# A change to a kernel

A Trainium2 kernel in Tile. Each change is traced through the code before it is run; then its result is given, and at the end why.

## The inputs

From the reference program:

~~~python
D_MODEL = 1024
BATCH = 1
SEQ = 256
DEPTH = 2
GRID_W = 64
CTX_LEN = 256
BRANCH_W = 256
HEAD_DIM = 64
N_BRANCHES = 4
N_MOD = 6
RWKV_HEADS = BRANCH_W // HEAD_DIM
RWKV_DECAY_LORA = 64
RWKV_A_LORA = 64
RWKV_G_LORA = 128
RWKV_COLS = 3 * BRANCH_W + RWKV_DECAY_LORA + RWKV_A_LORA + RWKV_G_LORA
RWKV_SPLITS = (BRANCH_W, 2 * BRANCH_W, 3 * BRANCH_W,
               3 * BRANCH_W + RWKV_DECAY_LORA, 3 * BRANCH_W + RWKV_DECAY_LORA + RWKV_A_LORA)
RWKV_GN_EPS = 64e-5
HYENA_COLS = 3 * BRANCH_W
HYENA_EMB = 33
HYENA_FILTER_HIDDEN = 64
HYENA_FAST_DECAY = 0.3
HYENA_SLOW_DECAY = 1.5
HYENA_TARGET = 1e-2
SCONV_COLS = 3 * BRANCH_W
ATTN_Q_HEADS = BRANCH_W // HEAD_DIM
ATTN_KV_HEADS = 2
Q_W = ATTN_Q_HEADS * HEAD_DIM
KV_W = ATTN_KV_HEADS * HEAD_DIM
ATTN_COLS = Q_W + 2 * KV_W
Q_BLOCK = 128
ROPE_THETA = 10000.0
RMS_EPS = 1e-6
GATE_COLS = N_BRANCHES * D_MODEL
OFF_HYENA = RWKV_COLS
OFF_SCONV = OFF_HYENA + HYENA_COLS
OFF_ATTN = OFF_SCONV + SCONV_COLS
TOP_K = 2
~~~

The reference program's inputs, by name, type and shape:

~~~text
x: float32 [1, 256, 1024]
c: float32 [1, 1024]
ctx: float32 [1, 256, 1024]
c_ctx: float32 [1024]
ada_w: float32 [2, 1024, 6144]
ada_b: float32 [2, 6144]
w_in: float32 [2, 1024, 7168]
rwkv_mu: float32 [2, 1024]
rwkv_w0: float32 [2, 2, 256]
rwkv_w_up: float32 [2, 2, 64, 256]
rwkv_a0: float32 [2, 2, 256]
rwkv_a_up: float32 [2, 2, 64, 256]
rwkv_g_up: float32 [2, 128, 256]
rwkv_k_k: float32 [2, 256]
rwkv_k_a: float32 [2, 256]
rwkv_r_k: float32 [2, 256]
rwkv_lnx_g: float32 [2, 256]
rwkv_lnx_b: float32 [2, 256]
hyena_conv: float32 [2, 3, 768]
hyena_w1: float32 [2, 33, 64]
hyena_b1: float32 [2, 64]
hyena_freq1: float32 [2, 64]
hyena_w2: float32 [2, 64, 64]
hyena_b2: float32 [2, 64]
hyena_freq2: float32 [2, 64]
hyena_w3: float32 [2, 64, 512]
hyena_skip: float32 [2, 256]
sconv_w: float32 [2, 3, 256]
attn_q_norm: float32 [2, 64]
attn_k_norm: float32 [2, 64]
w_branch: float32 [2, 4, 256, 1024]
w_out: float32 [2, 1024, 1024]
ln1_g: float32 [2, 1024]
ln1_b: float32 [2, 1024]
ln2_g: float32 [2, 1024]
ln2_b: float32 [2, 1024]
router_w: float32 [1024, 16]
router_bias: float32 [16]
exp_w1: float32 [2, 16, 1024, 512]
exp_w3: float32 [2, 16, 1024, 512]
exp_w2: float32 [2, 16, 512, 1024]
~~~

## The kernel

This version passes the check below. Parts that the changes do not touch are left out, as marked.

~~~python
import math
from contextlib import ExitStack
import numpy as np
import concourse.bass as bass
import concourse.tile as tile
from concourse import mybir
from concourse.bass import ds
from concourse._compat import with_exitstack
F32 = mybir.dt.float32
F32R = mybir.dt.float32r
I32 = mybir.dt.int32
U8 = mybir.dt.uint8
AF = mybir.ActivationFunctionType
OP = mybir.AluOpType
AX = mybir.AxisListType
D = 1024
# ... lines 17 to 20 left out
DE = 512
IN_COLS = 7168
ALPHA = (2 * DEPTH) ** 0.25
LN_EPS = 1e-6
GN_EPS = 64e-5
RMS_EPS = 1e-6
# ... lines 27 to 38 stand in the diff
        sizes = {0} | {q + 128 * k + 1 for q in set(room[p:]) for k in range(most // 128) if q + 128 * k < most}
        new = {}
        for (top, left), n in best.items():
            for v in sizes:
                if v <= min(top, left):
                    key = (most if p < 2 else v, left - v)
                    new[key] = max(new.get(key, 0), n + max(0, -(-(v - r) // 128)))
        best = new
    return max(best.values())
for _l in range(DEPTH):
    assert most_left(ROOM[_l], (4 - 2 * _l) * T, (2 - _l) * T) <= NOV[_l]
_CO = {}
def host_constants():
    f = np.float32
    cols = {}
    ident = np.eye(128, dtype=f)
    cols["ident"] = ident
# ... lines 56 to 61 left out
    cols["hones"] = hones
    i = np.arange(128)
    cols["tri"] = (i[:, None] < i[None, :]).astype(f)
    cols["ones"] = np.ones((128, 128), f)
# ... lines 66 to 69 left out
    cols["swap"] = sw
    half = 32
    inv = 10000.0 ** (-np.arange(0, half, 2, dtype=np.float64) / half)
    tt = np.arange(T)
    rows, colz = tt // 64, tt % 64
    ang = np.concatenate([rows[:, None] * inv, colz[:, None] * inv], -1)
    angc = np.repeat(ang, 2, axis=1).T
    angc = np.concatenate([angc, angc], 0)
    cols["cos"] = np.cos(angc).astype(f)
    cols["sin"] = np.sin(angc).astype(f)
# ... lines 80 to 82 left out
    cols["cT"] = cm.T.reshape(2, 128, 256).transpose(1, 0, 2).reshape(128, 512).astype(f)
    cols["sT"] = (-sm).T.reshape(2, 128, 256).transpose(1, 0, 2).reshape(128, 512).astype(f)
    cols["ci"] = (cm / 256).reshape(2, 128, 256).transpose(1, 0, 2).reshape(128, 512).astype(f)
    cols["si"] = (-sm / 256).reshape(2, 128, 256).transpose(1, 0, 2).reshape(128, 512).astype(f)
    t01 = np.linspace(0.0, 1.0, T, dtype=f)
    deltas = np.abs(np.linspace(math.log(1e-2) / 1.5, math.log(1e-2) / 0.3, C, dtype=f))
    win = np.exp(-t01[:, None].astype(np.float64) * deltas[None, :].astype(np.float64))
    cols["win"] = win.reshape(2, 128, 256).transpose(1, 0, 2).reshape(128, 512).astype(f)
    wpos = 2.0 * math.pi * np.arange(T, dtype=f)[:, None] / T
    fb = np.linspace(1e-4, 15, 16, dtype=f)[None, :]
    arg = (fb * wpos).astype(f).astype(np.float64)
# ... lines 94 to 96 left out
    cols["zT"] = zt
    cols["pr4"] = np.broadcast_to((4 - np.arange(4)).astype(f), (128, 4))
    cols["pr16"] = np.broadcast_to((16 - np.arange(16)).astype(f), (128, 16))
    cols["iota16"] = np.broadcast_to(np.arange(16).astype(f), (128, 16))
    e = np.zeros((128, 8, 32), f)
    for p in range(128):
        for c in range(8):
            e[p, c, p % 32 // 8 * 8 + c] = 1
    cols["iota"] = np.broadcast_to(np.arange(1, 129).astype(f), (128, 128))
    cols["lead"] = np.broadcast_to((np.array([2e5, 1e5] + [0] * 14) + 15 - np.arange(16)).astype(f), (128, 16))
# ... lines 107 to 113 stand in the diff
        off, parts = 0, []
        for k, v in cols.items():
            if pick(k):
                _CO[k] = (off, v.shape[1])
                off += v.shape[1]
                parts.append(np.asarray(v, f))
        blocks.append(np.ascontiguousarray(np.concatenate(parts, 1)))
# ... lines 121 to 128 left out
    return blocks[0], blocks[1], np.ascontiguousarray(np.concatenate(parts, 1).astype(f))
# ... lines 130 to 133 left out
def backbone(ctx: ExitStack, tc: tile.TileContext, a: dict, out: bass.AP, dbg=None):
    nc = tc.nc
    PE, ACT, DVE, POOL, SP = nc.tensor, nc.scalar, nc.vector, nc.gpsimd, nc.sync
# ... lines 137 to 139 left out
    dr = ctx.enter_context(tc.tile_pool(name="dr", bufs=1, space=bass.MemoryType.DRAM))
    ps = ctx.enter_context(tc.tile_pool(name="ps", bufs=1, space=PSUM))
    cnt = [0]
    def nm(s):
        cnt[0] += 1
        return f"{s}_{cnt[0]}"
    def wt(tag, shape, dt=F32, bufs=1):
        return wk.tile(shape, dt, tag=tag, name=nm(tag), bufs=bufs)
# ... lines 148 to 151 left out
    class Cut:
        def __init__(self, t):
            self.t, self.o = t, 0
        def __call__(self, n, parts=128):
            o = self.o
            self.o += n
            assert self.o <= self.t.shape[1]
# ... lines 159 to 169 left out
    def dump(name, ap):
        if dbg is not None and name in dbg:
# ... lines 172 to 187 left out
    PR = {}
# ... lines 189 to 192 left out
    def params():
# ... lines 194 to 197 left out
        for name, per in (("rwkv_mu", 8), ("rwkv_w0", 4), ("rwkv_a0", 4), ("rwkv_k_k", 2), ("rwkv_k_a", 2),
                          ("rwkv_r_k", 2), ("hyena_conv", 18), ("sconv_w", 6)):
            n = 2 * per
            SP.dma_start(prow[r0:r0 + n, :], rows_ap(a[name], 0, [[128, n], [1, 128]]))
            PR[name] = (r0, per)
            r0 += n
        for name in ("attn_q_norm", "attn_k_norm"):
            for hh in range(2):
                POOL.dma_start(prow[r0:r0 + 2, hh * 64:hh * 64 + 64], rows_ap(a[name], 0, [[64, 2], [1, 64]]))
# ... lines 207 to 212 left out
        assert r0 <= 128
        return prow
    def params_end(prow):
# ... lines 216 to 218 left out
        DVE.tensor_scalar(pd, pc, 0.5, None, op0=OP.mult)
        assert PR["rwkv_mu"] == (0, 8)
# ... lines 221 to 223 left out
    def col(name, l, j, t=pc):
        r, per = PR[name]
        i = r + l * per + j
# ... lines 227 to 238 left out
    def rsqrt(dst, x, n, add, tag="ln", scale=1.0):
        v = wt(f"rsq_v_{tag}", [128, 24 if tag == "at" else 4], bufs=1 if tag == "at" else 2)[:, :n]
# ... lines 241 to 244 left out
        if n <= 4:
            return POOL.tensor_tensor(dst, v, mhalf[:, :n], op=OP.pow).ins
        h = wt(f"rsq_h_{tag}", [128, 24 if tag == "at" else 4], I32, bufs=1 if tag == "at" else 2)[:, :n]
        DVE.tensor_scalar(h, v.bitcast(I32), 1, None, op0=OP.logical_shift_right)
        y = wt(f"rsq_y_{tag}", [128, 24 if tag == "at" else 4], I32, bufs=1 if tag == "at" else 2)[:, :n]
        DVE.tensor_scalar(y, h, -1.0, float(0x5F3759DF), op0=OP.mult, op1=OP.add)
        yf = y.bitcast(F32)
        t = wt(f"rsq_t_{tag}", [128, 24 if tag == "at" else 4], bufs=1 if tag == "at" else 2)[:, :n]
# ... lines 253 to 257 left out
    def split(src, hi, lo):
        first = ACT.activation(hi, src, AF.Copy)
        DVE.tensor_tensor(lo, src, hi.bitcast(F32), op=OP.subtract)
        return first.ins
# ... lines 262 to 283 left out
        PE.matmul(o, lh, rh, start=start, stop=False)
        PE.matmul(o, ll, rh, start=False, stop=False)
        PE.matmul(o, lh, rl, start=False, stop=stop)
# ... lines 287 to 290 left out
        return unit(tag, bufs=2 if tag == "ring" else 1)
# ... lines 292 to 298 left out
    def ada_steps(l, g):
        st = {}
        def fetch(k):
            st[k] = load(a["ada_w"], l * D * 6144 + k * 6144 + 2048 * g, [[8 * 6144, 128], [1, 2048]])
        def step(k):
            if k not in st:
                fetch(k)
# ... lines 306 to 309 left out
            for q in range(4):
                PE.matmul(po[32 * q:32 * q + 32, :], csf[:, 2 * k:2 * k + 32], t[:, 512 * q:512 * q + 512],
                          start=(k == 0), stop=(k == 7), skip_group_check=True)
# ... lines 313 to 329 left out
        if l == 0 and g == 0:
            for k in range(8):
                fetch(k)
        return [lambda k=k: step(k) for k in range(8)]
    pend = []
    def pump(n):
        for _ in range(min(n, len(pend))):
# ... lines 337 to 358 left out
    after = [None]
    def bn_part(st, x, h):
        DVE.bn_stats(st[:, h, :], x[:, 512 * h:512 * h + 512])
    def moments(dst, x, st=None, total=None):
        ag = wt("ln_ag", [128, 3], bufs=4)
        rs = wt("ln_rs", [128, 1], bufs=4)
        if total is None:
            if st is None:
# ... lines 367 to 373 left out
        ACT.activation(dst, x, AF.Square, bias=ag[:, 0:1], accum_out=ag[:, 1:2])
        after[0] = rsqrt(rs, ag[:, 1:2], 1, LN_EPS, scale=1.0 / D)
# ... lines 376 to 379 left out
        ACT.activation(dst, x, AF.Identity, scale=rs, bias=ag[:, 2:3])
    last = {}
    def go(eng, f, behind=None):
        with ExitStack() as st:
            if behind is not None:
                st.enter_context(tc.issue_after(behind))
            r = f()
        last[eng] = r.ins
        return r
    def spread(room, x, total, between):
# ... lines 390 to 392 left out
        go(ACT, lambda: ACT.activation(room, x, AF.Square, bias=ag[:, 0:1], accum_out=ag[:, 1:2]))
        if between is not None:
# ... lines 395 to 398 left out
    def ln_plain(dst, x, on_act, total=None):
# ... lines 400 to 404 left out
    def norm(dst, x, g, b, quick, mo, total=None):
# ... lines 406 to 415 left out
    def load_x(l, tiles):
        us = {}
        for i in tiles:
# ... lines 419 to 423 left out
    def sin_of(dst, x, k):
# ... lines 425 to 427 left out
        c2 = float((np.array([2 * math.pi - c1], np.float32).view(np.uint32) & np.uint32(0xFFFFF000)).view(np.float32)[0])
# ... lines 429 to 433 left out
    def hyena_filter(l):
        A, B = Cut(unit("R7")), Cut(unit("R8"))
# ... lines 436 to 438 left out
        w3, w1, w2, sk, kx = A(512, 64), A(64, 33), A(64, 64), A(256, 1), A(256, 64)
        q.dma_start(w1, a["hyena_w1"][l])
        q.dma_start(w2, a["hyena_w2"][l])
        q.dma_start(w3, a["hyena_w3"][l])
# ... lines 443 to 449 left out
        for j, (w, b, f) in enumerate(((w1, "hyena_b1", "hyena_freq1"), (w2, "hyena_b2", "hyena_freq2"))):
# ... lines 451 to 454 left out
        for tq in range(2):
            q = rps()
            PE.matmul(q, hd[:, tq * 128:tq * 128 + 128], w3, start=True, stop=True)
# ... lines 458 to 476 left out
    def build_hT(l, late=None):
        A = [unit("R9"), unit("TZ")]
        XT = [unit(t).rearrange("p (k c) -> p k c", c=512) for t in (("R0", "R1") if late else ("R4", "R8"))]
        hh, hl = [], []
        def parts():
            hh.extend(big("hA"))
            hl.extend(big("hB"))
        def modulate(k2, tp, src):
            ts_ = slice(tp * 256, tp * 256 + 256)
            m = MCOL[l]
            for j in range(2):
                k = 2 * k2 + j
                x, h, lo = XT[k // 4][:, k % 4, ts_], hh[k // 4][:, k % 4, ts_], hl[k // 4][:, k % 4, ts_]
                c1, c0 = m[:, tp, 1, k:k + 1], m[:, tp, 0, k:k + 1]
# ... lines 491 to 527 left out
    def build_hT1(arrive, second, third, ups):
        A = [unit("R9"), unit("TZ")]
        XT = [unit(t).rearrange("p (k c) -> p k c", c=512) for t in ("R4", "R8")]
        hh, hl = big("hA"), big("hB")
# ... lines 532 to 541 left out
        def modulate(tp, k2):
# ... lines 543 to 548 left out
            for j in range(2):
# ... lines 550 to 552 left out
                c1, c0 = m[:, tp, 1, k:k + 1], m[:, tp, 0, k:k + 1]
# ... lines 554 to 588 left out
        for c0, c1 in zip((n0,) + cuts, cuts + (512,)):
# ... lines 590 to 599 left out
        ACT.activation(dst, src, AF.Copy, scale=col("rwkv_mu", l, blk, pe))
# ... lines 601 to 616 left out
    def rwkv(l, hT, ctx_out):
# ... lines 618 to 675 left out
        def finish():
# ... lines 677 to 679 left out
            for g in range(t0 // 128, 4):
# ... lines 681 to 688 left out
                for h in range(4):
                    hs = slice(h * 64, h * 64 + 64)
# ... lines 691 to 693 left out
                for h in range(4):
                    hs = slice(h * 64, h * 64 + 64)
# ... lines 696 to 709 left out
    def rwkv_pair(l, s, b, emit, kTb, rTb, V, Y, wad, wa, bon, N8, TZ, FZ):
# ... lines 711 to 714 left out
        F = Cut(unit("R4"))
        kkr, kkd, at, lw = F(256), F(256), F(256), F(256)
# ... lines 717 to 723 left out
        hl = slice(2 * b, 2 * b + 2)
        ACT.activation(kkr, k_, AF.Copy, scale=col("rwkv_k_k", l, b))
        ACT.activation(at, k_, AF.Square, scale=col("rwkv_k_k", l, b))
# ... lines 727 to 784 left out
        qs = [rps(), rps()]
# ... lines 786 to 836 left out
        for lev in (levs if True else levs[1:]):
# ... lines 838 to 841 left out
            xs = wt("XS", [128, 8, 64])
            ACT.activation(xs.rearrange("p a b -> p (a b)"), q, AF.Copy)
            for u4 in range(2):
                q = rps()
                for j in range(4):
                    m = 4 * u4 + j
                    for hp in heads:
                        PE.matmul(q[hp, j * 128:j * 128 + 64], xs[hp, m, :], TZ[hp, m, 0, :], start=True, stop=True)
                    for hp in heads:
                        PE.matmul(q[hp, j * 128 + 64:j * 128 + 128], TZ[hp, m, 0, :], xs[hp, m, :],
# ... lines 852 to 859 left out
        xs = wt("XS", [128, 8, 64])
        ACT.activation(xs[lo_], q[lo_].rearrange("p (m t) -> p m t", m=8), AF.Copy)
# ... lines 862 to 865 left out
        for m in range(4):
            PE.matmul(q[lo_, m * 64:m * 64 + 64], TZ[lo_, m, 0, :], xs[lo_, m, :], start=True, stop=True)
        for m in range(4, 8):
            PE.matmul(q[hi_, m * 64 - 256:m * 64 - 192], xs[lo_, m, :], TZ[lo_, m, 0, :], start=True, stop=True)
        ACT.activation(FZ[lo_, 0:4, hi_], q[lo_, :256].rearrange("p (m t) -> p m t", m=4), AF.Copy)
        ACT.activation(FZ[hi_, 4:8, lo_], q[hi_, :256].rearrange("p (m t) -> p m t", m=4), AF.Copy)
        yield
        bs = slice(b * 128, b * 128 + 128)
        for step in range(2):
            for d in range(2):
# ... lines 876 to 879 left out
                gs = slice(g * 128, g * 128 + 128)
# ... lines 881 to 885 left out
                for q, hp in zip(qh, heads):
# ... lines 887 to 890 left out
                for q, hp in zip(qh, heads):
                    if emit:
                        PE.matmul(q[:, 256:384], be[hp, gs], ar[hp, g, 1, :], start=True, stop=True)
                for h, q in enumerate(qh):
# ... lines 895 to 907 left out
                for h in range(2):
                    PE.matmul(q[:, h * 64:h * 64 + 64], am[:, h, :128], Vg[:, h * 64:h * 64 + 64],
                              start=(first or h == 0), stop=first, skip_group_check=True)
                if not first:
                    PE.matmul(q[:, :128], ar[:, g, 0, :], S, start=False, stop=True, skip_group_check=True)
# ... lines 913 to 915 left out
                for h in range(2):
                    hv = slice(h * 64, h * 64 + 64)
                    PE.matmul(q[:, hv], FZ[:, 4 * d + 2 * g + h, :], R[:, hv], start=True, stop=True)
                W = wt("Wn", [128, 128], bufs=2)
                ACT.activation(W, q[:, :128], AF.Copy)
                if update:
# ... lines 922 to 927 left out
                    PE.matmul(q[:, :128], kb[:, 1, :], W, start=False, stop=True)
                if emit:
                    q2 = rps()
                    if not first:
                        PE.matmul(q2[:, :128], ar[:, g, 1, :], S, start=True, stop=False, skip_group_check=True)
                    for h in range(2):
                        hv = slice(h * 64, h * 64 + 64)
                        PE.matmul(q2[:, hv], am[:, h, 128:256], Vg[:, hv], start=first, stop=False,
                                  skip_group_check=True)
                        PE.matmul(q2[:, hv], am[:, h, 256:], W[:, hv], start=False, stop=True, skip_group_check=True)
# ... lines 938 to 949 left out
    def hyena(l, block, n0, kf):
        W_ = 512 - n0
        streams = range(W_ // 256)
        A = Cut(unit("R7"))
        yT = wt("y1", [128, 1024]).rearrange("p (b t) -> p b t", b=2)
        x0 = [A(W_) for _ in range(2)]
        uu = [A(512) for _ in range(2)]
# ... lines 957 to 982 left out
        for s in streams:
# ... lines 984 to 998 left out
            for b in range(2):
                for i, (m, mat, jb) in enumerate(((0, "ci", 0), (0, "ci", 1), (1, "si", 0), (1, "si", 1))):
# ... lines 1001 to 1008 left out
    def sconv(l, block, n0):
        W_ = 512 - n0
        A = Cut(unit("R5"))
        B = A if n0 else Cut(unit("R6"))
        bt = [A(W_) for _ in range(2)]
        ct = [A(W_) for _ in range(2)]
        cv = [B(W_) for _ in range(2)]
# ... lines 1016 to 1029 left out
    def attention(l, hT, ctx_out):
        n0 = 0 if ctx_out else 256
        A, B = Cut(unit("R5")), Cut(unit("R6"))
        kt, qs = A(512), [A(512), A(512)]
# ... lines 1034 to 1057 left out
        for qb in range(2):
            src = proj(w[:, :, qb], hT, n0)
            ACT.activation(tr[:, n0:], src, AF.Square)
            ACT.activation(qs[qb][:, n0:], src, AF.Copy, scale=col("attn_q_norm", l, 0))
# ... lines 1062 to 1068 left out
        rsqrt(rs, s0, 24, RMS_EPS, "at")
        for t in qs + [kt]:
# ... lines 1071 to 1081 left out
        DVE.tensor_tensor(kt, kt, q, op=OP.mult)
        rs8 = s0
        DVE.tensor_scalar(rs8, rs, 0.125, None, op0=OP.mult)
        yT = wt("y3", [128, 1024]).rearrange("p (b t) -> p b t", b=2)
        R = unit("R9")
        PTs = [R[:, :1024], R[:, 1024:], PT.rearrange("p j t -> p (j t)"), wt("y0", [128, 1024])]
        PTs = [t.rearrange("p (j t) -> p j t", j=4) for t in PTs]
        ap2 = [P_, tr]
        for s in ((0, 1) if ctx_out else (1,)):
            nk = 256 * (s + 1)
            for tt in range(2):
                g = 2 * s + tt
                gs = slice(g * 128, g * 128 + 128)
                for qb in range(2):
                    qq = [rps(), rps()]
                    for kv in range(2):
                        kp = slice(64 * kv, 64 * kv + 64)
                        PE.matmul(qq[kv][:, :nk], qs[qb][kp, gs], kt[kp, :nk], start=True, stop=True)
                    for kv, q in enumerate(qq):
# ... lines 1101 to 1113 left out
            for kv in range(2):
                q = ops()
                for j in range(nk // 128):
                    for qb in range(2):
                        PE.matmul(q[64 * qb:64 * qb + 64, :256], V[:, j, 64 * kv:64 * kv + 64], PTs[2 * kv + qb][:, j, :],
                                  start=(j == 0), stop=(j == nk // 128 - 1), skip_group_check=True)
# ... lines 1120 to 1123 left out
    def merge(l, hT, n0, ys, order, finish):
# ... lines 1125 to 1131 left out
        for oi, n in enumerate(order):
# ... lines 1133 to 1146 left out
            for db in range(8):
# ... lines 1148 to 1160 left out
                cs = slice((db % 2) * 128, (db % 2) * 128 + 128)
# ... lines 1162 to 1176 left out
    def out_proj(l, m, n0, tiles, consume):
        mh, ml = m
        for half in range(2):
            wsp = []
            for j in range(2):
                wv = load(a["w_out"], l * D * D + 4 * j * 128 * D + 512 * half, [[D, 128], [128 * D, 4], [1, 512]])
                for x in range(2):
                    u = unit((("R3", "R8", "hA0", "hB0"), ("R8", "R4", "cv0", "cv1"))[half][2 * j + x], F32R)
# ... lines 1185 to 1187 left out
                    wsp.append((hi, lo))
            for i in tiles:
                c0 = i * 128 - n0
                q = acc()
                for k in range(8):
                    hi, lo = wsp[k // 2]
                    mm3(q, (mh[k // 4][:, k % 4, c0:c0 + 128], ml[k // 4][:, k % 4, c0:c0 + 128]), (hi[:, k % 2, :], lo[:, k % 2, :]),
                        k == 0, k == 7)
                consume(i, half, q)
    def places(P, iota, q, nt, n, w):
        return DVE.tensor_tensor(P.rearrange("p i (x t) -> p i x t", x=n),
                                 iota[:, None, None, :w].to_broadcast([128, nt, n, w]),
                                 q[:, :, :, None].to_broadcast([128, nt, n, w]), op=OP.is_equal)
    def gather(P, hh, hl, dst):
        nt = len(hh)
        for k4 in range(2):
            q = ops()
            for j in range(4):
                ks = slice((4 * k4 + j) * 128, (4 * k4 + j) * 128 + 128)
                for i in range(nt):
                    for x, src in enumerate((hh[i], hl[i])):
                        PE.matmul(q[:, j * 128:j * 128 + 128], src[:, ks], P[:, i, :], start=(i == 0 and x == 0),
                                  stop=(i == nt - 1 and x == 1))
            ACT.activation(dst[:, 4 * k4:4 * k4 + 4, :].rearrange("p k t -> p (k t)"), q, AF.Copy)
        return dst
    banks = {"n": 0}
# ... lines 1214 to 1230 stand in the diff
            act = wt("XS", [128, 512])
            ACT.activation(act, p1, AF.Silu)
            if i % 2 == 0:
                aas["n"] += 1
                u = wt(("y2", "y3")[aas["n"] % 2], [128, 1024])
            t = u[:, i % 2 * 512:i % 2 * 512 + 512]
            DVE.tensor_tensor(t.rearrange("p (k c) -> p c k", k=4), act.rearrange("p (c k) -> p c k", k=4),
                              p3.rearrange("p (c k) -> p c k", k=4), op=OP.mult)
            q = ops()
            for jj in range(4):
                PE.transpose(q[:, jj * 128:jj * 128 + 128], t[:, jj * 128:jj * 128 + 128], ident)
            DVE.tensor_copy(t, q)
# ... lines 1243 to 1258 stand in the diff
            for h in range(2):
                ACT.activation(yo[:, h * 512:h * 512 + 512], p[h], AF.Copy)
            ACT.dma_start(d, yo)
    def moe(l, hh, hl, s, nt, crit, closing):
        M1, M2 = Cut(wt("gt", [128, 512], bufs=2)), Cut(wt("gt", [128, 512], bufs=2))
        N_ = nt * 16
        G = 4 * nt
        def te(M):
            return M(N_).rearrange("p (i e) -> p i e", e=16)
        TT = DVE.tensor_tensor
        sel, sm, o1, o2, tmp, oh = [te(M1) for _ in range(6)]
# ... lines 1270 to 1277 stand in the diff
        token = fixed[:, 16:20]
        fixed = [fixed[:, c:c + 16] for c in (0, 20, 36, 52, 68)]
        TT(sel, s, rbias[:, None, :].to_broadcast([128, nt, 16]), op=OP.add)
        v = sel.rearrange("p i (g x y) -> p (i g) x y", g=4, x=2)
        c2 = kk.rearrange("p i (y z) -> p (i y) z", z=2)[:, :2 * G].rearrange("p (x g) z -> p x g z", x=2)
# ... lines 1283 to 1302 left out
        DVE.tensor_reduce(mx, gs, axis=AX.X, op=OP.max)
# ... lines 1304 to 1310 left out
        before = ex
# ... lines 1312 to 1316 left out
        PE.matmul(q[:, :N_], cc("tri"), oh.rearrange("p i e -> p (i e)"), start=True, stop=False, skip_group_check=True)
        PE.matmul(q[:, 16:32], cc("ones"), oh[:, 0], start=False, stop=nt == 2, skip_group_check=True)
        if nt == 4:
            PE.matmul(q[:, 32:64], cc("ones"), before[:, 2:4].rearrange("p i e -> p (i e)"), start=False, stop=True,
                      skip_group_check=True)
# ... lines 1322 to 1328 stand in the diff
            for j in range(tiles):
                if j % 2 == 0:
                    u = unit(("R4", "R8")[xu[0] % 2])
                    xu[0] += 1
                out.append(u[:, j % 2 * D:j % 2 * D + D].rearrange("p (k t) -> p k t", k=8))
            return out
        def rows_of(P):
            q = ops()
            for i in range(nt):
                PE.matmul(q[:, 0:1], P[:, i, :], token[:, i:i + 1], start=(i == 0), stop=(i == nt - 1))
            ix = wt("m_ix", [128, 1], I32, bufs=4)
            DVE.tensor_copy(ix, q[:, 0:1])
            if xu[2] % 2 == 0:
                xu[1] = unit(("hA0", "hA1", "hB0")[xu[2] // 2 % 3])
            t = xu[1][:, xu[2] % 2 * D:xu[2] % 2 * D + D]
            xu[2] += 1
            POOL.indirect_dma_start(out=t, out_offset=None, in_=hrow,
                                    in_offset=bass.IndirectOffsetOnAxis(ap=ix[:, 0:1], axis=0))
            return t
        def turned(t, dst):
            for k4 in range(2):
                q = ops()
                for j in range(4):
                    ks = slice((4 * k4 + j) * 128, (4 * k4 + j) * 128 + 128)
# ... lines 1353 to 1392 stand in the diff
        DVE.tensor_copy(pos, qv)
        DVE.tensor_copy(ct, q[:, 64:80])
        U = wt("y1", [128, 1024]).rearrange("p (x a b) -> p x a b", x=4, b=16)
        key, rank, base, room = ov[:, 0], ov[:, 1:2], ov[:, 2:3], ov[:, 3:4]
        DVE.scalar_tensor_tensor(key, ct, 16.0, fixed[0], op0=OP.mult, op1=OP.add)
# ... lines 1398 to 1408 left out
        qs = wt("Ss", [128, 128], bufs=2)[:, :nt * 16].rearrange("p (i e o) -> p i e o", i=nt, o=1)
        TT(prod, qp[:, :, None, :].to_broadcast([128, nt, 16, 16]), by_place[:, None].to_broadcast([128, nt, 16, 16]),
           op=OP.mult)
        DVE.tensor_reduce(qs, prod, axis=AX.X, op=OP.add)
        qs = qs[:, :, :, 0]
# ... lines 1414 to 1416 left out
        for j, o in enumerate((o1, o2)):
# ... lines 1418 to 1423 left out
        for o, c in ((room, 1), (base, 2)):
# ... lines 1425 to 1429 left out
        TT(over, ct, room[:, 0], op=OP.subtract)
        DVE.tensor_scalar(left, over, 0.5, None, op0=OP.is_gt)
        for k in range(1, (nt * 128 - min(ROOM[l]) + 127) // 128):
# ... lines 1433 to 1437 left out
        TT(ex[:, :NOV[l]], upto[:, None, :].to_broadcast([128, NOV[l], 16]),
           i16[:, :NOV[l], None].to_broadcast([128, NOV[l], 16]), op=OP.is_le)
        DVE.tensor_reduce(exr[:, 16:16 + NOV[l]], ex[:, :NOV[l]], axis=AX.X, op=OP.add)
        DVE.tensor_scalar(exi[:, 16:16 + NOV[l]], exr[:, 16:16 + NOV[l]].rearrange("p a b -> p (a b)"), 15.0, None, op0=OP.min)
        TT(over, upto, left, op=OP.subtract)
        DVE.tensor_scalar(over, over, 128.0, float(XB), op0=OP.mult, op1=OP.add)
        TT(over, over, room[:, 0], op=OP.subtract)
        TT(over, over, base[:, 0], op=OP.subtract)
        TT(kk, pos, room.to_broadcast([128, nt, 16]), op=OP.is_ge)
        TT(kk, kk, over[:, None, :].to_broadcast([128, nt, 16]), op=OP.mult)
        TT(pos, pos, kk, op=OP.add)
        TT(pos, pos, base.to_broadcast([128, nt, 16]), op=OP.add)
        rf = wt("m_rf", [128, nt, 2, 1])
        for j, o in enumerate((o1, o2)):
# ... lines 1452 to 1456 left out
        DVE.tensor_scalar(ro, rf.rearrange("p i j o -> p i (j o)"), 1.0 - XB, None, op0=OP.add)
# ... lines 1458 to 1462 left out
        def half(w, e, x):
            n = a[w].shape[3]
            per = 2048 // n
            if isinstance(e, int):
                t = load(a[w], (l * NE + e) * D * DE + x * 2048, [[4096, 128], [1, 2048]])
            else:
                t = ring()
                SP.dma_start(t.rearrange("p (k c) -> p k c", k=per), a[w][l][ds(e, 1)]
# ... lines 1471 to 1504 stand in the diff
            DVE.tensor_scalar(ro, ro, -128.0, None, op0=OP.add)
            places(P, iota, q2[:, 0], nt, 1, 128)
# ... lines 1507 to 1514 stand in the diff
    hrow = dr.tile([512, D], F32, tag="hrow", name="hrow")
    yd = dr.tile([XB + 128 * max(NOV), D], F32, tag="yd", name="yd")
    load_x(0, (0, 1, 2, 3))
    for l in range(DEPTH):
        ctx_out = l < DEPTH - 1
        n0 = 0 if ctx_out else 256
        tiles = [0, 1, 2, 3] if ctx_out else [2, 3]
        streams = (0, 1) if ctx_out else (1,)
        if l == 0:
# ... lines 1524 to 1526 left out
            ahead.append(win(0, 11))
# ... lines 1528 to 1535 left out
            with tc.issue_after(MCOL["last"].ins):
# ... lines 1537 to 1540 left out
        else:
            order = ExitStack()
            for ins in (last[POOL], gated[0]):
                order.enter_context(tc.issue_after(ins))
# ... lines 1545 to 1552 left out
        if l == 0:
            z = wt("XS", [128, 4, 128]).rearrange("p a b -> p (a b)")
            POOL.memset(z, 0.0)
            for j in range(max(NOV)):
                for h in range(2):
                    POOL.dma_start(yd[XB + j * 128:XB + j * 128 + 128, h * 512:h * 512 + 512], z)
# ... lines 1559 to 1569 left out
        load_x(l, tiles)
        for i in tiles:
# ... lines 1572 to 1575 left out
        sts = {i: wt("ln_st1", [128, 2, 6], bufs=4) for i in tiles}
        def consume(i, half, q):
            hs = slice(512 * half, 512 * half + 512)
            t = TM[:, (nn[0] % 4) * 512:(nn[0] % 4) * 512 + 512]
            nn[0] += 1
            DVE.tensor_tensor(t, q, ga[i // 2][:, hs], op=OP.mult)
            eng = DVE if half == 1 and i == tiles[-1] else POOL
            eng.tensor_tensor(X[i][:, hs], X[i][:, hs], t, op=OP.add)
            bn_part(sts[i], X[i], half)
        out_proj(l, mpair, n0, tiles, consume)
# ... lines 1586 to 1591 left out
        sc_ = wt("m_s", [128, 4, 16])[:, :len(tiles), :]
# ... lines 1593 to 1595 left out
        room = [slots[j] for j in ((1, 1, 3, 0) if ctx_out else (1, 2))]
        hh, hl = [], []
        def parts(ii):
# ... lines 1599 to 1602 left out
            hh.append(h)
            hl.append(lo)
            return POOL.tensor_tensor(lo, slots[ii], h.bitcast(F32), op=OP.subtract)
        q = ops()
        for ii, i in enumerate(tiles):
# ... lines 1608 to 1618 left out
            m_, rs = spread(room[ii], x, total, scaled if room[ii] is not t else None)
            if room[ii] is t:
# ... lines 1621 to 1635 left out
        la = ACT.activation(sc_.rearrange("p i e -> p (i e)"), q[:, :16 * len(tiles)], AF.Tanh, scale=0.5)
        lp = la
        for ii in range(len(hh), len(tiles)):
            lp = parts(ii) or lp
        DVE.tensor_scalar(sc_, sc_, 0.5, 0.5, op0=OP.mult, op1=OP.add)
        rows = {}
        def closing(l=l, streams=streams, rows=rows):
            GF, G2 = unit("ring", bufs=2), unit("ring", bufs=2)
            rows["g"], rows["b"] = bc_row(G2[:, :D], a["ln2_g"], l * D), bc_row(G2[:, D:], a["ln2_b"], l * D)
            for s in streams:
                rows[s] = mod_row(GF[:, s * D:s * D + D], l, s, 5)
            if l == 0:
                rg["tags"], rg["n"] = ("R3",), 0
                ahead.append(win(1, 11))
        ri, gw = moe(l, hh, hl, sc_, len(tiles), (la.ins,) if ctx_out else (la.ins, lp.ins), closing)
        u0, u1 = unit("R0"), unit("R1")
        ups = [(u0[:, :D], u0[:, D:]), (u1[:, :D], u1[:, D:])]
        if ctx_out:
            ups = [(wt("y0", [128, D]), wt("y1", [128, D])), (wt("y2", [128, D]), wt("y3", [128, D]))] + ups
        for ii, i in enumerate(tiles):
            ya, yb = ups[ii]
            for j, t in ((0, ya), (1, yb)):
                POOL.indirect_dma_start(out=t, out_offset=None, in_=yd,
                                        in_offset=bass.IndirectOffsetOnAxis(ap=ri[:, ii, j:j + 1], axis=0))
        def arrive(ii):
            ya, yb = ups[ii]
            before = residual.get(ii - 2)
            gated[:] = [go(ACT, lambda: ACT.activation(ya, ya, AF.Copy, scale=gw[:, 0, ii])).ins]
            go(DVE, lambda: DVE.scalar_tensor_tensor(ya, yb, gw[:, 1, ii], ya, op0=OP.mult, op1=OP.add), before)
            go(DVE, lambda: DVE.tensor_tensor(ya, ya, rows[tiles[ii] // 2], op=OP.mult))
        mos, residual = {}, {}
        gated = []
        def second(ii):
            i, u = tiles[ii], ups[ii][0]
            total = wt("ln_sm", [128, 1], bufs=4)
            residual[ii] = go(DVE, lambda: DVE.scalar_tensor_tensor(X[i], X[i], ALPHA, u, op0=OP.mult, op1=OP.add,
                                                                    accum_out=total)).ins
            ag, rs = mos[ii] = spread(u, X[i], total,
                                      lambda m: DVE.scalar_tensor_tensor(ups[ii][1], X[i], m, rows["g"], op0=OP.add, op1=OP.mult))
        def third(ii):
            i = tiles[ii]
            total = wt("ln_sx", [128, 1], bufs=4)
            go(DVE, lambda: DVE.scalar_tensor_tensor(X[i], ups[ii][1], mos[ii][1], rows["b"], op0=OP.mult, op1=OP.add,
# ... lines 1679 to 1683 left out
        else:
# ... lines 1685 to 1687 left out
            for ii, i in enumerate(tiles):
                third(ii)
                ACT.dma_start(rows_ap(out, (i - 2) * 128 * D, [[D, 128], [1, D]]), X[i])
_INS = ['x', 'c', 'ctx', 'c_ctx', 'ada_w', 'ada_b', 'w_in', 'rwkv_mu', 'rwkv_w0', 'rwkv_w_up', 'rwkv_a0', 'rwkv_a_up',
# ... lines 1692 to 1694 left out
        'router_bias', 'exp_w1', 'exp_w3', 'exp_w2']
# ... lines 1696 to 1711 left out
~~~

## The check

Each version is built for the chip and then run in the instruction-level simulator with its race detector on. The run must end, and the outputs must be finite and agree with the reference within bounds. A version can fail by a data race, a semaphore race, a deadlock, NaN or inf, wrong values, a read of memory that it has not written, or a refusal by the build. The simulator fills memory that was never written with NaN and refuses most reads of bytes that still belong to an earlier tile. Tile gives a tile its slot at its first write; tiles of one tag take their slots in the order in which the code first writes them, while other ready work may be reordered; a deadlock over slots is found when the kernel is built. The race detector takes semaphore waits and drains, with what follows from them, as order. Queue order serves between TensorE's matmuls and transposes, except in the row-tile case below; on another engine it does not order a compute instruction's write after an earlier compute instruction's read, whatever the distance. It also counts as data races, when nothing orders them, two engines on one PSUM bank and 32-partition quadrant, reads included; two matmuls from different row tiles of one tiling mode into one bank and quadrant; and two Pool instructions in which different Q7 cores both read or both write the same 16 partitions, the cores being counted from each operand's start partition. A wait on an engine's compute instruction covers its earlier compute instructions. Most reads of SBUF or PSUM bytes last written under another tensor's name are refused, padding included.

## Change 1, to the kernel above

~~~diff
--- before.py
+++ after.py
@@ -27,12 +27,36 @@
 KAPPA = math.exp(-0.5)
 CUT = 0
 FIN = (1, 1)
-ROOM = ([128, 128, 384, 256, 128, 128] + [64] * 10, [64, 64, 128, 128] + [64] * 12)
-WORK = ([(0, 1, 1), (1, 1, 1), (14, 2, 1), (2, 1, 3), (12, 2, 1), (3, 1, 2), (10, 2, 1), (4, 1, 1), (5, 1, 1),
-         (8, 2, 1), (6, 2, 1)],
-        [(0, 2, 1), (2, 1, 1), (3, 1, 1)] + [(p, 2, 1) for p in range(4, 16, 2)])
-XB = max(sum(r) for r in ROOM)
-NOV = (10, 5)
+PLAN = ([[[(0, 128)]],
+         [[(1, 64), (7, 64)]],
+         [[(2, 128)], [(2, 128)], [(2, 32), (5, 96)]],
+         [[(8, 64), (9, 32), (10, 32)]],
+         [[(3, 128)], [(3, 64), (6, 64)]],
+         [[(4, 96), (14, 32)]],
+         [[(11, 32), (12, 32), (13, 32), (15, 32)]]],
+        [[[(0, 64), (1, 64)]],
+         [[(2, 96), (15, 32)]],
+         [[(3, 64), (4, 64)]],
+         [[(5, 64), (6, 32), (7, 32)]],
+         [[(8, 32), (9, 32), (10, 32), (11, 32)]],
+         [[(12, 32), (13, 32), (14, 32)]]])
+def places_of(plan):
+    room, base, rows, at = [0] * 16, [None] * 16, [], 0
+    for group in plan:
+        rows.append(at)
+        for t in group:
+            c = 0
+            for p, w in t:
+                if base[p] is None:
+                    base[p] = at + c
+                assert base[p] + room[p] == at + c and (w == 128 or c % 32 == w % 32 == 0) and c + w <= 128
+                room[p] += w
+                c += w
+            at += 128
+    return room, base, rows, at
+ROOM, BASE, FIRST, ROWS = zip(*(places_of(p) for p in PLAN))
+XB = max(ROWS)
+NOV = (14, 10)
 def most_left(room, total, most):
     best = {(most, total): 0}
     for p, r in enumerate(room):
@@ -107,7 +131,7 @@
     cols["token"] = (np.arange(4)[None, :] * 128 + np.arange(128)[:, None]).astype(f)
     for l in range(DEPTH):
         cols[f"room{l}"] = np.broadcast_to(np.array(ROOM[l], f), (128, 16))
-        cols[f"base{l}"] = np.broadcast_to((np.cumsum(ROOM[l]) - ROOM[l]).astype(f), (128, 16))
+        cols[f"base{l}"] = np.broadcast_to(np.array(BASE[l], f), (128, 16))
     early = ("win", "zT", "iota", "lead", "token", "room0", "base0", "room1", "base1")
     blocks = []
     for pick in (lambda k: k not in early, lambda k: k in early):
@@ -1214,17 +1238,24 @@
     def xbank():
         banks["n"] += 1
         return (acc, rps, rps, acc, rps, lambda: bank("ada", 1))[banks["n"] % 6]()
-    def expert_in(xs, w1, w3, n):
-        W = 128 // n
+    def strips(t):
+        out, c = [], 0
+        for p, w in t:
+            while w:
+                n = 128 if w == 128 else 64 if w >= 64 and c % 64 == 0 else 32
+                out.append((p, c, n))
+                c, w = c + n, w - n
+        return out
+    def expert_in(xs, w1, w3, group):
         pp = []
         for w in (w1, w3):
             qs = [xbank() for _ in xs]
             for k in range(8):
-                for x in range(n):
-                    c = slice(W * x, W * x + W)
-                    for q, t in zip(qs, xs):
-                        PE.matmul(q[c, :], t[:, k, c], w[x](k), start=(k == 0), stop=(k == 7),
-                                  skip_group_check=n > 1)
+                for q, t, g in zip(qs, xs, group):
+                    for p, c0, n in strips(g):
+                        c = slice(c0, c0 + n)
+                        PE.matmul(q[c, :], t[:, k, c], w[p](k), start=(k == 0), stop=(k == 7),
+                                  skip_group_check=n < 128)
             pp.append(qs)
         aa = []
         for i, (p1, p3) in enumerate(zip(*pp)):
@@ -1243,16 +1274,15 @@
             aa.append(t.rearrange("p (k t) -> p k t", k=4))
         return aa
     aas = {"n": 0}
-    def expert_out(aa, w2, n, ydst):
-        W = 128 // n
+    def expert_out(aa, w2, group, ydst):
         py = [[xbank(), xbank()] for _ in aa]
         for k in range(4):
             for h in range(2):
-                for x in range(n):
-                    c = slice(W * x, W * x + W)
-                    for p, t in zip(py, aa):
-                        PE.matmul(p[h][c, :], t[:, k, c], w2[x](k)[:, h * 512:h * 512 + 512], start=(k == 0),
-                                  stop=(k == 3), skip_group_check=n > 1)
+                for o, t, g in zip(py, aa, group):
+                    for p, c0, n in strips(g):
+                        c = slice(c0, c0 + n)
+                        PE.matmul(o[h][c, :], t[:, k, c], w2[p](k)[:, h * 512:h * 512 + 512], start=(k == 0),
+                                  stop=(k == 3), skip_group_check=n < 128)
         for p, d in zip(py, ydst):
             aas["y"] = aas.get("y", 0) + 1
             yo = wt("y1", [128, 1024]) if aas["y"] % 2 else unit("R7")[:, :1024]
@@ -1270,8 +1300,8 @@
         gs, go = [M1(4 * nt).rearrange("p (i g) -> p i g", g=4) for _ in range(2)]
         qp, pos, kk = te(M2), te(M2), te(M2)
         ct, ov = M1(16), M1(64).rearrange("p (x e) -> p x e", e=16)
-        iota = M2(128)
-        ex = M2(160).rearrange("p (n e) -> p n e", e=16)
+        iota = wt("Wn", [128, 128], bufs=2)
+        ex = M2(240).rearrange("p (n e) -> p n e", e=16)
         POOL.dma_start(iota, a["cse"][:, _CO["iota"][0]:_CO["iota"][0] + 128])
         fixed = wt("Wn", [128, 128], bufs=2)[:, :84]
         POOL.dma_start(fixed, a["cse"][:, _CO["lead"][0]:_CO["lead"][0] + 84])
@@ -1322,7 +1352,7 @@
         PE.matmul(q[:, 64:80], cc("ones"), before[:, nt, :], start=True, stop=True, skip_group_check=True)
         qv = q[:, :N_].rearrange("p (i e) -> p i e", e=16)
         DVE.scalar_tensor_tensor(qp, qv, 1.0, oh, op0=OP.add, op1=OP.mult)
-        work = WORK[l]
+        work = PLAN[l]
         xu = [0, None, 0]
         def room_for(tiles):
             out = []
@@ -1353,40 +1383,41 @@
                     PE.transpose(q[:, j * 128:j * 128 + 128], t[:, ks], ident)
                 ACT.activation(dst[:, 4 * k4:4 * k4 + 4, :].rearrange("p k t -> p (k t)"), q, AF.Copy)
             return dst
+        def choices(g, queue, dt):
+            seen = {}
+            for j, t in enumerate(work[g]):
+                P = wt("y0", [128, 1024], dt)[:, j % 2 * 512:j % 2 * 512 + nt * 128]
+                P = P.rearrange("p (i t) -> p i t", i=nt)
+                c, x = 0, 0
+                while x < len(t):
+                    p, w = t[x]
+                    n = 1
+                    if not seen.get(p):
+                        while x + n < len(t) and t[x + n] == (p + n, w) and not seen.get(p + n):
+                            n += 1
+                    qj = queue[:, :, p:p + n]
+                    if seen.get(p):
+                        qj = wt("m_rq", [128, 2, 4, 2], bufs=1)[:, 0, :nt, :1]
+                        DVE.tensor_scalar(qj, queue[:, :, p:p + 1], float(-seen[p]), None, op0=OP.add)
+                    marks.append(places(P[:, :, c:c + n * w], iota, qj, nt, n, w).ins)
+                    for y in range(n):
+                        seen[p + y] = seen.get(p + y, 0) + w
+                    c, x = c + n * w, x + n
+                if c < 128:
+                    DVE.memset(P[:, :, c:].bitcast(F32) if dt is not F32 else P[:, :, c:], 0.0)
+                yield P
         def chosen_rows(g, queue):
-            p0, n, tiles = work[g]
-            out = []
             if xu[2] % 2:
                 xu[2] += 1
-            for j in range(tiles):
-                P = wt("y0", [128, 1024])[:, j % 2 * 512:j % 2 * 512 + nt * 128]
-                P = P.rearrange("p (i t) -> p i t", i=nt)
-                qj = queue[:, :, p0:p0 + n]
-                if j:
-                    qj = wt("m_rq", [128, 2, 4, 2], bufs=1)[:, 0, :nt, :1]
-                    DVE.tensor_scalar(qj, queue[:, :, p0:p0 + 1], -128.0 * j, None, op0=OP.add)
-                marks.append(places(P, iota, qj, nt, n, 128 // n).ins)
-                out.append(rows_of(P))
-            return out
+            return [rows_of(P) for P in choices(g, queue, F32)]
         def inputs(g, queue):
-            p0, n, tiles = work[g]
-            out = []
-            for j, dst in enumerate(room_for(tiles)):
-                P = wt("y0", [128, 1024], F32R)[:, j % 2 * 512:j % 2 * 512 + nt * 128]
-                P = P.rearrange("p (i t) -> p i t", i=nt)
-                qj = queue[:, :, p0:p0 + n]
-                if j:
-                    qj = wt("m_rq", [128, 2, 4, 2], bufs=1)[:, 0, :nt, :1]
-                    DVE.tensor_scalar(qj, queue[:, :, p0:p0 + 1], -128.0 * j, None, op0=OP.add)
-                marks.append(places(P, iota, qj, nt, n, 128 // n).ins)
-                out.append(gather(P, hh, hl, dst))
-            return out
+            return [gather(P, hh, hl, dst) for P, dst in zip(choices(g, queue, F32R), room_for(len(work[g])))]
         marks = list(crit)
         direct = nt == 2
         if direct:
             xs = inputs(0, qp)
         else:
-            xs = [turned(t, d) for t, d in zip(chosen_rows(0, qp), room_for(work[0][2]))]
+            xs = [turned(t, d) for t, d in zip(chosen_rows(0, qp), room_for(len(work[0])))]
         first = list(marks)
         with tc.issue_after(marks[-1]):
             pump(1)
@@ -1471,34 +1502,35 @@
                              .rearrange("o (p k) c -> p (o k) c", k=2 * per)[:, x * per:(x + 1) * per, :])
             return lambda k: t[:, k % per * n:(k % per + 1) * n]
         def fetch(w, es):
-            hs = [[half(w, e, x) for e in es] for x in range(2)]
+            hs = [{p: half(w, e, x) for p, e in es.items()} for x in range(2)]
             per = D * DE // a[w].shape[3] // 256
-            return [lambda k, j=j: hs[k // per][j](k) for j in range(len(es))]
+            return {p: lambda k, p=p: hs[k // per][p](k) for p in es}
         def expert(x, most=NE - 1):
             return SP.value_load(exi[0:1, x:x + 1], min_val=0, max_val=most)
-        starts = [sum(ROOM[l][:p]) for p in range(16)]
-        for g, (p0, n, tiles) in enumerate(work):
-            es = [p if p < 2 else expert(p) for p in range(p0, p0 + n)]
-            queue = qs if g + 1 < len(work) and work[g + 1][0] > 1 else qp
+        for g, group in enumerate(work):
+            ps_ = sorted({p for t in group for p, _ in t})
+            es = {p: p if p < 2 else expert(p) for p in ps_}
+            queue = qs if g + 1 < len(work) and max(p for t in work[g + 1] for p, _ in t) > 1 else qp
             if not direct and g + 1 < len(work):
                 rows = chosen_rows(g + 1, queue)
             with ExitStack() as order:
                 if g == 0:
                     for mk in first:
                         order.enter_context(tc.issue_after(mk))
-                aa = expert_in(xs, fetch("exp_w1", es), fetch("exp_w3", es), n)
+                aa = expert_in(xs, fetch("exp_w1", es), fetch("exp_w3", es), group)
             if g + 1 < len(work):
                 if direct:
                     xs = inputs(g + 1, queue)
                 else:
-                    xs = [turned(t, d) for t, d in zip(rows, room_for(work[g + 1][2]))]
-            expert_out(aa, fetch("exp_w2", es), n,
-                       [yd[starts[p0] + 128 * j:starts[p0] + 128 * j + 128, :] for j in range(tiles)])
+                    xs = [turned(t, d) for t, d in zip(rows, room_for(len(work[g + 1])))]
+            expert_out(aa, fetch("exp_w2", es), group,
+                       [yd[FIRST[l][g] + 128 * j:FIRST[l][g] + 128 * j + 128, :] for j in range(len(group))])
         closing()
         with tc.For_i(0, nc.values_load(ni[0:1, 0:1], min_val=0, max_val=NOV[l]), 1) as jv:
             ev = SP.value_load(exi[0:1, ds(jv + 16, 1)], min_val=0, max_val=NE - 1)
             rg["tags"], rg["n"] = ("R0", "R1", "R9", "TZ", "R2", "cv0"), 0
-            ws = [fetch(w, [ev]) for w in ("exp_w1", "exp_w3", "exp_w2")]
+            ws = [fetch(w, {0: ev}) for w in ("exp_w1", "exp_w3", "exp_w2")]
+            one = [[(0, 128)]]
             P = wt("y0", [128, 1024], F32R if direct else F32)[:, :nt * 128].rearrange("p (i t) -> p i t", i=nt)
             q2 = wt("m_rq", [128, 2, 4, 2], bufs=1)[:, :, :nt, :1]
             DVE.tensor_copy(q2[:, :, :, 0], ro.rearrange("p i j -> p j i"))
@@ -1507,8 +1539,8 @@
             for i in range(nt):
                 DVE.scalar_tensor_tensor(P[:, i], iota, q2[:, 1, i], P[:, i].bitcast(F32) if direct else P[:, i], op0=OP.is_equal, op1=OP.add)
             dst = room_for(1)[0]
-            aa = expert_in([gather(P, hh, hl, dst) if direct else turned(rows_of(P), dst)], ws[0], ws[1], 1)
-            expert_out(aa, ws[2], 1, [yd[ds(jv * 128 + XB, 128), :]])
+            aa = expert_in([gather(P, hh, hl, dst) if direct else turned(rows_of(P), dst)], ws[0], ws[1], one)
+            expert_out(aa, ws[2], one, [yd[ds(jv * 128 + XB, 128), :]])
         rg["tags"], rg["n"] = ("ring",), 0
         cvr["tags"], cvr["n"] = ("cv0", "cv1"), 0
         return ri, gw
~~~

### Trace

1. Hunks in order.
- `PLAN` and `places_of` replace `ROOM`/`WORK`. They give `ROOM`, `BASE`, `FIRST` and `XB`, and `NOV` becomes (14, 10), which sizes `yd` and the overflow loop.
- The `base{l}` constants now come from `BASE`.
- `strips` is new. `expert_in` writes PSUM partition strips of 128, 64 or 32, with weights in a dict keyed by place.
- `expert_out` uses the same strips.
- `iota` moves from `M2` to a tile of tag "Wn" (bufs=2), and `ex` grows to 240 columns.
- `work = PLAN[l]`.
- `choices` builds `P` (tag "y0") and adds a `DVE.memset` on unfilled columns.
- `fetch` and the group loop now take up to four experts per group through the weight ring.
- The overflow loop passes `one`.

2. Constants.
- Layer 0 has 1+1+3+1+2+1+1 = 10 tiles, so 1280 rows. Layer 1 has 6 tiles, so 768 rows, and `XB` = 1280.
- The assert in `places_of` holds. Place 2 has base 256 and then covers 384 and 512 contiguously, giving room 288. Place 5 sits at 544 and place 3 at 768, with room 192.
- `ROOM[0]` = [128,64,288,192,96,96,64,64,64,32×7].
- `ROOM[1]` = [64,64,96,64,64,64,32×10].

3. Does `most_left(...) <= NOV` hold? An overflow tile needs a count of room+1, and each further tile costs 128 more. Counts from place 2 upward do not increase.
- Layer 0 has total 1024 and most 512. Place 0 costs 129 and place 1 costs 65. Setting places 2 to 15 all to 33 costs 462 and gives 7 tiles (places 9 to 15).
- Raising places 2 to 8 to 65 costs 224 more and adds places 6, 7 and 8, for 10 tiles at 686.
- Adding places 1 and 0 gives 12 tiles at 880, and one more tile on place 1 gives 13 at 1008.
- Another route raises places 2 to 5 to 97 for 128 more, giving 12 tiles at 814. Places 1 and 0 then give 14 at 1008. A fifteenth costs at least 96 more, so 14 <= 14.
- Layer 1 has total 512. Setting places 2 to 15 to 33 costs 462 and gives 10 tiles, with 50 left, below the 65 that place 0 needs. So 10 <= 10, and both asserts close.

4. Column space in `M2`. With nt=4 the cut is 3×64 + 240 = 432 <= 512. `ex` has 15 rows against `NOV` 14. The lines that size `exi` and `exr` (16+14 = 30 columns needed) are left out. The zeroing loop `for j in range(max(NOV))` follows `yd`, whose shape grows with it.

5. Does `iota` in "Wn" exhaust the two slots? `iota` and `fixed` are both "Wn" with bufs=2, so both slots are held. `iota` is read up to the `For_i` body. No printed line in `moe` takes a third "Wn" tile: `qs` uses "Ss". The earlier `W` tiles of `rwkv_pair` are finished before `moe`. `POOL.dma_start(iota, ...)` writes all 128 columns before any read, so this closes on the printed lines.

6. `choices` by hand.
- Group (1,64),(7,64) makes two `places` calls, at c=0 and c=64.
- Group 2 of layer 0: tile 0 uses the queue directly, tile 1 uses offset −128, and tile 2 uses −256 with width 32. Place 5 follows at c=32 with width 96, so c ends at 128.
- In (11,32),(12,32),(13,32),(15,32), the first three merge with n=3 over columns 0:96, and place 15 takes 96:128.
- With n>1, `P[:, :, c:c+n*w].rearrange("p i (x t) -> p i x t")` only splits the last dimension, which is legal.
- Tokens past the room find no match in `iota[:w]` and go to the overflow rows. All row positions agree with `BASE`.

7. The added memset. Only the last group of layer 1, (12,13,14)×32, ends with c=96. Layer 1 is `direct`, so `P` is F32R, and the line is `DVE.memset(P[:, :, 96:].bitcast(F32), 0.0)`. These columns then feed the `gather` matmuls as an F32R operand. Every other writer of an F32R `P` writes at dtype F32R, and the bitcast in the overflow loop is on a read. Whether the build accepts an F32-typed write into an F32R matmul operand, the Trainium skill does not say. This stays open as a possible refusal. Coverage is complete, so `gather` reads no unwritten byte. `yd` rows 736:768 are written by the full-tile DMA from `yo`.

8. That same group in PSUM. `strips` gives partitions 0:32, 32:64 and 64:96 only, so no matmul in `expert_in` writes partitions 96:128 of `p1` or `p3`. The next line, `ACT.activation(act, p1, AF.Silu)`, reads all 128 partitions, and so does the `tensor_tensor` on `p3`. `expert_out` likewise copies the whole of `p[h]` while writing only 96 partitions. The memset clears `P` but touches no bank. The new `xbank()` tile therefore holds an earlier tile's bytes in quadrant 3, provided `acc`, `rps` and `bank` make a fresh tile per call. Their definitions are left out, but `bank("ada", 1)` has the form tag plus bufs. Such a read is refused on every schedule, but only in the last fixed group of layer 1.

9. Strips and accumulation. Place 5 at c=32 with w=96 splits into (32,32) and (64,64). Place 4 with w=96 splits into (0,64) and (64,32). All starts match the tile sizes. The Trainium skill, "PSUM — Partial Sum Buffer", states that a starting matmul clears bits only in the quadrants it writes and that groups in different quadrants of a bank are independent. Each strip owns whole quadrants, and K is 128 throughout, so there are no row tiles. The sums stay intact.

10. The weight ring. `fetch` loads `hs = [{p: half(...)} for x in range(2)]`: the x=0 halves of all places first, then the x=1 halves. In `expert_in` the loop is k-outer. At k=0 every place's x=0 half is read, and each stays live until k=3 (per=4).
- A group of four places, as in layer 0's last group, therefore needs four ring units live at once.
- With three places, such as (8,9,10) in layer 0 group 3, it needs three.
- The passing plan needed two at most.
- If the ring has fewer slots than places, the DMA of the last place waits for a release at k=3, while the k=0 matmul of that place precedes it in the code.
- The printed `unit(tag, bufs=2 if tag == "ring" else 1)` shows two slots for the default ring. The overflow loop sets six tags, and `moe` ends by resetting `rg["tags"]` to ("ring",). The lines that set `rg["tags"]` for the group loop lie in 1458 to 1462 or earlier and are left out, so the slot count there is unknown. The reset of `cvr` at the end is consistent with a wider ring during `moe`, but it does not establish one. This stays open as a possible deadlock at build.

11. Registers. Up to four `value_load` results are live on SP per group, against two before. The Trainium skill does not say whether that is a limit.

12. Ranking. Step 7 (a refusal) and step 10 (a slot deadlock) would be met first, at build, but both rest on unprinted lines or unknown builder behaviour. Step 8 follows from printed lines: the Silu reads partitions 96:128 of a bank that the three 32-wide strips never write. The forecast is a refused read of another tile's PSUM bytes in the last group of layer 1.

Verdict before the run: it reads memory that it has not written, or goes out of bounds (chance of passing: 7 in 100).

### Result

The version read memory that it had not written, or went out of bounds.

~~~text
RuntimeError: Attempt to read data for psum tensor ada_1930_12572 (id: 800) accessed memory that's potentially conflicting with
  - ada_1879_12253 (line 185, id: 791)
~~~

## Trying a fix

Step 8 found this: psum tensor `ada_1930_12572` (id 800) is likely an `xbank` tile whose partitions 96:128 still belong to `ada_1879_12253` (id 791, line 185). A repair must write that quadrant; widening place 14 to 64 does so in both expert functions.

~~~diff
--- before.py
+++ after.py
@@ -40,5 +40,5 @@
          [[(5, 64), (6, 32), (7, 32)]],
          [[(8, 32), (9, 32), (10, 32), (11, 32)]],
-         [[(12, 32), (13, 32), (14, 32)]]])
+         [[(12, 32), (13, 32), (14, 64)]]])
 def places_of(plan):
     room, base, rows, at = [0] * 16, [None] * 16, [], 0
~~~

Every printed tile now sums to 128, so `strips` writes all four quadrants before any full read, and the partial memset no longer runs. Tile and row totals stay at 6 and 768. A larger room cannot raise the overflow maximum, so 10 still holds. `ROOM[1]` now rises from 32 to 64 at place 14, but layer 0 also has rising rooms. The main risk is a second fault in the overflow loop that the first one hid. Chance of passing: 86 in 100.

The patched version passed the check.

The pass confirms that covering partitions 96:128 removes the refused read. Writing that quadrant is not the only possible repair, as the try had it: narrowing every later access to 96 partitions, down to the write into `yd`, would also avoid the read. That was not tried. It does not test `[(12, 32), (13, 32), (14, 32)]` with its last strip covered otherwise, and the patched version was not run on a chip. The patch cures the fault without added order. It gives up the 32-row width of place 14. The memset in `choices` stays, unreached; an `assert c == 128` there would stop a later short tile.

## Why change 1 failed

The rule comes from the check: most reads of SBUF or PSUM bytes last written under another tensor's name are refused. The message reports one such read. By the printed calls, `p1` of the last group of layer 1 is call 65 of `xbank`, and 65 % 6 = 5 selects `bank("ada", 1)`, which fits the name `ada`; this assumes that no left-out line calls `xbank`. By the code, the full reads of `p3` and `p[h]` in that group have the same gap. In the passing kernel `n` strips of `128 // n` covered every partition, so the full reads met none left unwritten.

On a chip likely only the checker objects (not run). Each row of `t` is one token. After the transposes, the stale rows become columns 96:128, which no strip `t[:, k, c]` reads. `yd` rows 736:768 belong to no place, and overflow rows start at `XB` = 1280.

The trace in hindsight. Step 8 holds and decided the case. It rested on the left-out definitions of `acc`, `rps` and `bank`, so step 12 is too strong where it says that step 8 follows from printed lines. The message's two "ada" names show separate tiles for that bank; it says nothing of `acc` and `rps`.

The failing version's build completed, which settles three doubts: the F32-typed memset into the F32R `P` (step 7), the ring deadlock with four places (step 10) and the SP registers (step 11). The patched version keeps the four-place groups and never reaches the memset, so its pass adds nothing on step 7. That pass also settles step 4's left-out sizes for `NOV` = (14, 10), in the simulator only.

To carry over. When a change splits a matmul output into partition strips, check for every group in the plan that the strips add up to all partitions that the evacuating instruction reads. Zeroing columns of the SBUF operand writes nothing into the PSUM tile.
